# A change to a kernel

A Trainium2 kernel in raw Bass. Each change is traced through the code before it is run; then its result is given, and at the end why.

## The inputs

From the reference program:

~~~python
D_MODEL = 1024
BATCH = 1
SEQ = 256
DEPTH = 1
HEAD_DIM = 64
MIX_WIDTH = D_MODEL
ATT_HEADS = 8
GDN_HEADS = 8
ATT_WIDTH = ATT_HEADS * HEAD_DIM
GDN_WIDTH = GDN_HEADS * HEAD_DIM
MOBA_BLOCK = 256
MOBA_TOPK = 3
MOBA_QCHUNK = 32
GDN_CHUNK = 64
CONV_WIDTH = 4
D_FF = 4 * D_MODEL
REL_BUCKETS = 32
REL_MAX_EXACT = 16
REL_MAX_DIST = 128
EPS = 1e-6
IN_SIZES = [ATT_WIDTH, ATT_WIDTH, ATT_WIDTH, 3 * GDN_WIDTH, GDN_WIDTH, GDN_HEADS, GDN_HEADS]
IN_COLS = sum(IN_SIZES)
CONV_WIDTH_2 = D_MODEL
CONV_K = 3
RET_HEADS = 4
RET_QK_DIM = D_MODEL // RET_HEADS
RET_V_DIM = 2 * RET_QK_DIM
RET_QK = RET_HEADS * RET_QK_DIM
RET_V = RET_HEADS * RET_V_DIM
CHUNK = 128
ROPE_BASE = 10000.0
D_FF_2 = -(-8 * D_MODEL // (3 * 256)) * 256
IN_SIZES_2 = (CONV_WIDTH_2, CONV_WIDTH_2, CONV_WIDTH_2, RET_QK, RET_QK, RET_V, RET_V, D_MODEL, D_MODEL)
N_IN = sum(IN_SIZES_2)
_drawn_inputs = setup_inputs
def setup_inputs(seed=0):
    out = dict(first_inputs(seed))
    for name, value in second_inputs(seed + 1).items():
        if name != "x":
            out[name + "_2"] = value
    return out
def setup_inputs(seed=0):
    import zlib
    import numpy as np
    out = dict(_drawn_inputs(seed))
    spreads = {}
    factors = {'g_ret_2': 6.306, 'g_ffn_2': 3.732}
    for name, (base, spread) in spreads.items():
        noise = np.random.default_rng([zlib.crc32(name.encode()), seed]).standard_normal(out[name].shape)
        drawn = base * np.exp(spread * noise) if base else spread * noise
        out[name] = __import__('jax').numpy.asarray(drawn.astype(out[name].dtype))
    for name, factor in factors.items():
        out[name] = (out[name] * factor).astype(out[name].dtype)
    return out
~~~

## The kernel

This version passes the check below. Parts that the changes do not touch are left out, as marked.

~~~python
import math
from contextlib import ExitStack
import numpy as np
import concourse.bass as bass
from concourse import mybir
F32 = mybir.dt.float32
FR = mybir.dt.float32r
ALU = mybir.AluOpType
ACT = mybir.ActivationFunctionType
AXX = mybir.AxisListType.X
EPS = 1e-6
S = 256
D = 1024
RR = 3
HR = 4
# ... lines 16 to 117 left out
        self.sem, self.at, self.strict = sem, {}, False
    def begin(self, e):
        self.e, self.n, self.met, self.arrivals = e, 0, {}, {}
    def tick(self, *names):
        self.n += 1
        for name in names:
            self.at[name] = self.n
        return 1
    def mark(self, name):
        self.at[name] = self.n
    def wait_ge(self, by, name):
        value = by.at[name] if self.strict else by.at.get(name, 1)
        if value and self.met.get(by, 0) < value:
            self.met[by] = value
            self.e.wait_ge(by.sem, value)
    def wait_dma(self, sem, value=16):
# ... lines 134 to 149 left out
def halves(a):
    return a.rearrange("p (a s) -> p a s", a=2)
# ... lines 152 to 157 left out
def memory(nc, top):
    M = Memory()
    def sb(stack, name, shape, dt=F32):
        return stack.enter_context(nc.sbuf_tensor("t_" + name, shape, dt))
    M.banks = top.enter_context(nc.psum_tensor("banks", [128, 8, 512], F32))
    M.bank = [M.banks[:, i, :] for i in range(8)]
    M.raw = sb(top, "raw", [128, RR, U])
    M.wh = sb(top, "wh", [128, HR, U], FR)
    M.wl = sb(top, "wl", [128, HR, U], FR)
    M.hx = sb(top, "hx", [128, 8, 2, S], FR)
    M.hh, M.hl = M.hx[:, :, 0, :], M.hx[:, :, 1, :]
    M.x = sb(top, "x", [128, 2, D])
    M.xt = sb(top, "xt", [128, 2, D])
    M.ident = sb(top, "ident", [128, 128])
    M.small = sb(top, "small", [128, 256])
    st = M.st = sb(top, "st", [128, 128])
    M.half = sb(top, "half", [128, 128])
    hold = sb(top, "hold", [128, 2048])
    M.wbc = hold[:, 0:1024]
    M.junk, M.junk2 = hold[:, 1024:1536], hold[:, 1536:2048]
    M.ms, M.mp, M.part, M.xpart = st[:, 0:2], st[:, 2:4], st[:, 4:8], st[:, 8:12]
    M.lg, M.sp = st[:, 16:24], st[:, 24:32]
    M.mv, M.rs = st[:, 40:44].rearrange("p (n w) -> p n w", w=2), st[:, 44:46]
# ... lines 181 to 185 left out
        M.dU = sb(p1, "dU", [128, 16, 128])
        M.AT = hold[:].rearrange("p (s n) -> p s n", n=128)
# ... lines 188 to 191 left out
        M.ng8 = kb[:, 0, 0:384]
        M.X = cin1[:, 0:2048].rearrange("p (s n) -> p s n", s=16)
        M.sq = cin1[:, 0:2048]
        M.zz = cin1[:, 2048:3072].rearrange("p (t n) -> p t n", t=2)
        M.XT = M.xt[:].rearrange("p t (s n) -> p (t s) n", n=128)
        M.kT = cout1[:, 0:1024].rearrange("p (j s) -> p j s", j=4)
        M.kq = cout1[:, 1024:3072].rearrange("p (j c w n) -> p j c w n", j=4, c=2, w=2)
        M.kd = tm[:, 0, 0:512]
        M.triu, M.nstrict, M.ones, M.near, M.same, delta, M.cap = (tab[:, i, :] for i in range(7))
        M.delta = delta[:, 0:BASE]
        M.oh = cout1[0:32, 0:384]
        M.ng = cout1[0:8, 512:896]
        M.rb = cout1[0:32, 1024:1032]
        M.rrow = cout1[0:8, 1280:1664]
        M.ab = M.dU[:, 0:2, :].rearrange("p a n -> p (a n)")
        M.sa, M.eb = (gs[:, i:i + 16].rearrange("p (c h) -> p c h", c=2) for i in (0, 16))
        M.sa1, M.eb1, M.sn = gs[:, 0:16], gs[:, 16:32], gs[:, 32:48]
        M.ea, M.beta, M.graw, M.gcum = gs[:, 48:56], gs[:, 56:72], gs[:, 72:88], gs[:, 88:104]
        M.eg, M.kdx, M.rn, M.so = gs[:, 104:120], gs[:, 120:136], gs[:, 136:168], gs[:, 176:192]
        M.ab_ = M.ng8[:, 0:128].rearrange("p (s i) -> p s i", i=BASE)
        M.xc = M.ng8[:, 128:256].rearrange("p (s i) -> p s i", i=BASE)
        M.pr = M.ng8[:, 256:384].rearrange("p (s i) -> p s i", i=BASE)
        M.co = M.sq[:, 1024:2048]
        U0 = kb[:].rearrange("p c (s n) -> p (c s) n", n=128)
        U1 = M.kT.rearrange("p j (s n) -> p (j s) n", n=128)
        M.Ug = (U0[:, 0:4, :], U0[:, 4:8, :], U1[:, 0:4, :], U1[:, 4:8, :])
        M.zt = cout1[:, 0:1024].rearrange("p (c n) -> p c n", c=2)
        M.vn, M.S1 = tm[:, 1, 0:512], tm[:, 1, 512:768]
        M.o_all = M.sq[:, 0:1024].rearrange("p (c n) -> p c n", c=2)
        M.qs, M.r1 = M.sq[:, 1024:1536], M.sq[:, 1536:2048]
        M.osq = kb[:].rearrange("p c n -> p (c n)")
# ... lines 223 to 230 left out
        M.up = sb(p2, "up", [128, 2, 512])
        M.tail = sb(p2, "tail", [128, 2, 512])
        M.rl = sb(p2, "rl", [128, 2, 512])
        M.sqb = sb(p2, "sqb", [128, 2, 512])
        M.mh = sb(p2, "mh", [128, 6, S], FR)
        M.ml = sb(p2, "ml", [128, 6, S], FR)
    with ExitStack() as p3:
        M.ya = sb(p3, "ya", [128, 2, D])
        M.Dm = sb(p3, "Dm", [128, 4, 512])
        M.vv = sb(p3, "vv", [128, 2, 512])
# ... lines 241 to 251 left out
        M.gt = sb(p3, "gt", [128, 4, S])
        M.rt = sb(p3, "rt", [128, 2, 512])
        M.ry = sb(p3, "ry", [128, 4, S])
        M.rh = sb(p3, "rh", [128, 4, S], FR)
        M.rlo = sb(p3, "rlo", [128, 4, S], FR)
        M.sg = sb(p3, "sg", [128, 2, 2, 512])
        M.gh = sb(p3, "gh", [128, 8, S], FR)
        M.gl_ = sb(p3, "gl_", [128, 8, S], FR)
        M.bn = sb(p3, "bn", [128, 2, 8])
    with ExitStack() as p4:
        M.gl = sb(p4, "gl", [128, 2, 512])
        M.gsum = sb(p4, "gsum", [128, 2, 512])
        M.usum = sb(p4, "usum", [128, 2, 512])
        M.gtail = sb(p4, "gtail", [128, 2, 512])
        M.utail = sb(p4, "utail", [128, 2, 512])
        M.fh = sb(p4, "fh", [128, 4, S], FR)
        M.fl = sb(p4, "fl", [128, 4, S], FR)
    return M
def build(nc, A, out):
    with ExitStack() as top:
        M = memory(nc, top)
        PE, AC, DV, PO = (Line(top.enter_context(nc.semaphore(n + "_done"))) for n in ("pe", "act", "dve", "pool"))
# ... lines 274 to 278 left out
        at = {}
        H, W = (M.hh, M.hl), (M.wh, M.wl)
        bank, st, gs, tab, ident = M.bank, M.st, M.gs, M.tab, M.ident
        acc = [[0, 1], [2, 3]]
        TAPS = [("tap", a, 3) for a in range(8)]
        def par(name):
            a, w = SM[name]
            return M.small[:, a:a + w]
        def tensor(e):
            q = PE
            q.begin(e)
            free, turn, unit = [None] * 8, [0], [0]
            def take(tile, b=None):
                if b is None:
                    b = 4 + turn[0] % 4
                    turn[0] += 1
                at[tile] = b
                return b
            def opened(b):
                if free[b]:
                    q.wait_ge(*free[b])
            def drain(b, by, name):
                free[b] = (by, name)
            def next_unit():
                i = unit[0]
                unit[0] += 1
                return i
            def all_of(by, name):
                return lambda k: q.wait_ge(by, name)
            def transpose(o, i):
                q.wait_dma(LD["ident"])
                return e.transpose(o, i, ident[:])
            def b_unit(tile, arrived, by, name, kind="B", k_outer=False, mid=None):
                b, i = take(tile), next_unit()
                assert PLAN[i][0] == kind, (i, PLAN[i], tile)
                h = i % HR
                nt = 1 if kind == "Z" else 2
                q.wait_ge(DV, ("lo", i))
                opened(b)
# ... lines 318 to 321 left out
                for n_, (c, k) in enumerate(order):
                    arrived(k)
                    for n, (w, a) in enumerate(((0, 0), (0, 1), (1, 0))):
                        if k_outer:
                            first, last = n_ == 0 and n == 0, n_ == len(order) - 1 and n == 2
                        else:
                            first, last = k == 0 and n == 0, k == 7 and n == 2
                        m = e.matmul(bank[b][:, c * S:c * S + S],
                                     W[w][:, h, k * 128 * nt + c * 128:k * 128 * nt + c * 128 + 128],
                                     H[a][:, k, :], start=first, stop=last, skip_group_check=k_outer)
                        if n_ == len(order) - 1 and n == 2:
                            m.then_inc(q.sem, q.tick(tile, ("unit", i)))
                    if mid and n_ == 7:
                        mid()
                drain(b, by, name)
            def wide_unit(tile, arrived, by, name, mid=None):
                turn[0] += turn[0] % 2
                b, i = take(tile), next_unit()
                take((tile, 1))
                assert PLAN[i][0] == "B" and b % 2 == 0, (i, PLAN[i], tile)
                h = i % HR
                q.wait_ge(DV, ("lo", i))
                opened(b)
                opened(b + 1)
                for k in range(8):
                    arrived(k)
                    for w in range(2):
                        for c in range(2):
                            wk = slice(k * 256 + c * 128, k * 256 + c * 128 + 128)
                            if w == 0:
                                e.matmul(bank[b + c], M.wh[:, h, wk], M.hx[:, k, :, :].rearrange("p a s -> p (a s)"),
                                         start=k == 0, stop=False)
                            else:
                                m = e.matmul(bank[b + c][:, 0:S], M.wl[:, h, wk], M.hh[:, k, :], start=False,
# ... lines 356 to 362 stand in the diff
            def a_unit(kind, name, act, arrived, ks, outs, first, last, hooks={}):
                i = next_unit()
                assert PLAN[i][0] == kind, (i, PLAN[i], name)
                h = i % HR
                q.wait_ge(DV, ("lo", i))
                nk, ncb = len(ks), len(outs[0])
                if last:
                    order = [(t, kk) for t in range(2) for kk in range(nk)]
                else:
                    order = [(t, kk) for kk in range(nk) for t in range(2)]
                met = set()
                for n_, (t, kk) in enumerate(order):
                    arrived(ks[kk])
                    if first and t not in met:
                        met.add(t)
                        for b in outs[t]:
                            opened(b)
                    for n, (a, w) in enumerate(((0, 0), (0, 1), (1, 0))):
                        for c in range(ncb):
                            m = e.matmul(bank[outs[t][c]][:], act[a][:, ks[kk], t * 128:t * 128 + 128],
                                         W[w][:, h, kk * 512 * ncb + c * 512:kk * 512 * ncb + c * 512 + 512],
                                         start=first and kk == 0 and n == 0, stop=last and kk == nk - 1 and n == 2)
                            if n == 2 and c == ncb - 1 and kk == nk - 1:
# ... lines 386 to 392 stand in the diff
                q.wait_ge(DV, ("lo", i0))
                for t in range(2):
                    steps = [(0, kk, n, c) for kk in range(2) for n in range(3) for c in range(2)]
                    steps += [(1, kk, n, c) for c in range(2) for kk in range(2) for n in range(3)]
                    for n_, (u, kk, n, c) in enumerate(steps):
                        if t == 0 and n_ == 12:
# ... lines 399 to 404 stand in the diff
                        m = e.matmul(bank[outs[t][c]][:], act[a][:, k, t * 128:t * 128 + 128],
                                     W[w][:, (i0 + u) % HR, kk * 1024 + c * 512:kk * 1024 + c * 512 + 512],
                                     start=False, stop=u == 1 and kk == 1 and n == 2)
                        if kk == 1 and n == 2 and u == 1:
                            m.then_inc(q.sem, q.tick((name, t, c), *[("unit", i0 + 1)] * (t * c)))
                        elif kk == 1 and n == 2 and c == 1:
                            m.then_inc(q.sem, q.tick(*[("unit", i0)] * t))
            def c_block(name, arrived, drains, mid=None, banks=(None, None)):
                outs = [[take((name, t), banks[t])] for t in range(2)]
                a_unit("C", (name, "first"), H, arrived, range(0, 4), outs, True, False)
                if mid:
                    mid()
                a_unit("C", name, H, arrived, range(4, 8), outs, False, True)
                for t in range(2):
                    drain(outs[t][0], *drains[t])
            def turn_x(g):
                bs = [take(("turn", g, p)) for p in range(4)]
                for b in bs:
                    opened(b)
                for t in range(2):
                    for p, b in enumerate(bs):
                        for kk in range(2):
                            k = 2 * p + kk
                            q.wait_ge((DV, AC)[p // 2], ("xn", g, t, p // 2))
                            m = transpose(bank[b][:, kk * S + t * 128:kk * S + t * 128 + 128],
                                          M.xt[:, t, k * 128:k * 128 + 128])
                            if kk == 1 and t == 1:
                                m.then_inc(q.sem, q.tick(("turn", g, p)))
                for p, b in enumerate(bs):
                    drain(b, DV, ("xl", g, 2 * p + 1))
            def between(g, drains):
                i0 = next_unit()
                next_unit()
                assert PLAN[i0][0] == PLAN[i0 + 1][0] == "C"
                for t in range(2):
                    bs = [take(("turn", g, t, 0), 2 * t), take(("turn", g, t, 1), 2 * t + 1),
                          take(("turn", g, t, 2)), take(("turn", g, t, 3))]
                    for p, b in enumerate(bs):
                        opened(b)
                        for kk in range(2):
                            q.wait_ge((DV, AC)[p // 2], ("xn", g, t, p // 2))
                            m = transpose(bank[b][:, kk * 128:kk * 128 + 128],
                                          M.xt[:, t, (2 * p + kk) * 128:(2 * p + kk) * 128 + 128])
                            if kk == 1:
                                m.then_inc(q.sem, q.tick(("turn", g, t, p)))
                    for p, b in enumerate(bs):
                        drain(b, DV, ("xl", g, t, 2 * p + 1))
                    bo = take(("first", g, t))
                    opened(bo)
                    for k in range(8):
                        q.wait_ge(DV, ("lo", i0 + k // 4))
                        for n, (a, w) in enumerate(((0, 0), (0, 1), (1, 0))):
                            q.wait_ge(DV, ("xl", g, t, k))
                            m = e.matmul(bank[bo][:], H[a][:, k, t * 128:t * 128 + 128],
                                         W[w][:, (i0 + k // 4) % HR, (k % 4) * 512:(k % 4) * 512 + 512],
                                         start=k == 0 and n == 0, stop=k == 7 and n == 2)
                            if n == 2 and k == 3:
                                m.then_inc(q.sem, q.tick(*[("unit", i0)] * t))
                            elif n == 2 and k == 7:
                                m.then_inc(q.sem, q.tick(("first", g, t), *[("unit", i0 + 1)] * t))
                    drain(bo, *drains[t])
# ... lines 466 to 472 left out
            x_in = lambda k: q.wait_ge(DV, ("xl", "in", k))
# ... lines 474 to 534 left out
                         start=True, stop=True).then_inc(q.sem, q.tick(("S", h)))
# ... lines 536 to 716 left out
            a_pair("mix", H, lambda k, t: q.wait_ge(DV, ("yl", t)), (4, 5, 6, 7), acc, lambda: turn_y(1))
            for t in range(2):
                for c in range(2):
                    drain(2 * t + c, DV, ("m", "mlp", t, c))
            between("mlp", [(AC, ("up", t)) for t in range(2)])
            x_mlp = lambda k: q.wait_ge(DV, ("xl", "mlp", 1, k))
# ... lines 723 to 738 left out
            a_pair("mlp", (M.mh, M.ml), lambda k, t: q.wait_ge(DV, ("ml", 14 if k // 2 == 14 % 3 else 15)),
# ... lines 740 to 745 left out
            x_mix2 = lambda k: q.wait_ge(DV, ("xl", "mix2", 1, k))
# ... lines 747 to 778 left out
            def turn_merged(cb):
                for p in (2 * cb, 2 * cb + 1):
                    b = take(("mt", p))
                    opened(b)
                    for t in range(2):
                        for kk in range(2):
                            k = 2 * p + kk
                            q.wait_ge(DV, ("mg", t, cb))
                            m = transpose(bank[b][:, kk * S + t * 128:kk * S + t * 128 + 128],
                                          M.xt[:, t, k * 128:k * 128 + 128])
                    m.then_inc(q.sem, q.tick(("mt", p)))
                    drain(b, DV, ("mgl", p))
            def sigmoid_block(which, cb, mid=None):
                c_block(("sg", which, cb), x_mix2, [(AC, ("sg", which, cb, t)) for t in range(2)], mid)
            for h in range(4):
# ... lines 794 to 798 left out
                bs = [take(("rv", h, n)) for n in range(2)]
                for n, b in enumerate(bs):
                    opened(b)
# ... lines 802 to 811 left out
                else:
                    for k in range(2):
                        a_unit("A", ("wr", h, k), (M.rh, M.rlo), lambda k: q.wait_ge(DV, ("rlo", h - 1, k // 2)),
                               (2 * k, 2 * k + 1), acc, h == 1 and k == 0, False)
                for u in range(2):
                    b = take(("rtt", h, u))
                    opened(b)
# ... lines 819 to 826 left out
                    sigmoid_block(1, 0)
            for k in range(2):
                a_unit("A", ("wr", 4, k), (M.rh, M.rlo), lambda k: q.wait_ge(DV, ("rlo", 3, k // 2)),
                       (2 * k, 2 * k + 1), acc, False, k == 1)
            for t in range(2):
                drain(2 * t, DV, ("mg0", t))
                drain(2 * t + 1, AC, ("yr1", t))
            sigmoid_block(1, 1, lambda: turn_merged(0))
            merged = lambda k, t=0: q.wait_ge(DV, ("mgl", k // 2))
# ... lines 836 to 851 stand in the diff
                           all_of(DV, ("fl", i - 1)), (0, 1), acc, i == 1, False)
            a_pair("ff", (M.fh, M.fl), lambda k, t: q.wait_ge(DV, ("fl", 9 if k // 2 else 10)), (2, 3, 0, 1), acc)
            assert unit[0] == len(PLAN)
        def scalar(e):
            q = AC
            q.begin(e)
            done, unit = [0], [0]
            def hi(upto):
                while done[0] < min(upto + 1, len(PLAN)):
                    i = done[0]
                    done[0] += 1
                    r, h = i % RR, i % HR
                    n = 1024 if PLAN[i][0] == "Z" else U
                    q.wait_dma(raw_in[r], 16 * (i // RR + 1))
                    if i >= HR:
                        q.wait_ge(PE, ("unit", i - HR))
                    e.copy(M.wh[:, h, 0:n], M.raw[:, r, 0:n]).then_inc(q.sem, q.tick(("hi", i)))
            def next_unit():
                hi(unit[0] + AHEAD)
                unit[0] += 1
            def square_of(a, o, name):
                q.wait_ge(q, "junk")
                e.activation(M.junk, a, ACT.Square, scale=1.0 / 32, accum_out=o).then_inc(q.sem, q.tick(name, "junk"))
            q.at["junk"] = 0
            def norm_x(g, t):
                for c in range(2):
                    q.wait_ge(DV, ("add", g, t, c))
                    square_of(M.x[:, t, cols(c)], M.xpart[:, 2 * t + c:2 * t + c + 1], ("xsq", g, t, c))
            def scale_x(g, t):
                q.wait_ge(PO, ("rstd", g, t))
                e.activation(M.xt[:, t, cols(1)], M.x[:, t, cols(1)], ACT.Copy,
                             scale=M.ms[:, t:t + 1]).then_inc(q.sem, q.tick(("xn", g, t, 1)))
            def turn_x(g, w):
                for k in range(8):
                    b = at["turn", g, k // 2]
                    q.wait_dma(LD["small"])
                    q.wait_ge(PE, ("turn", g, k // 2))
# ... lines 889 to 901 stand in the diff
                                     ACT.Copy, scale=w[:, k:k + 1]).then_inc(q.sem, q.tick(("xh", g, t, k)))
                    if t == 1:
                        hi(unit[0] + 3)
                        unit[0] += 2
                for t in range(2):
                    q.wait_ge(PE, ("first", g, t))
                    e.copy(dst[:, t, :], bank[at["first", g, t]][:]).then_inc(q.sem, q.tick(taken(t)))
            e.dma_start(ident[:], A["ident"]).then_inc(LD["ident"], 16)
            e.dma_start(M.small[:, 0:NSM], A["small"]).then_inc(LD["small"], 16)
            for t in range(2):
                q.wait_dma(LD[f"x{t}"])
                square_of(M.x[:, t, cols(1)], M.xpart[:, 2 * t + 1:2 * t + 2], ("xsq", "in", t, 1))
                scale_x("in", t)
            hi(0)
            turn_x("in", par("pre_mix"))
# ... lines 917 to 919 left out
            cw = par("conv1").rearrange("p (a k) -> p a k", k=4)
# ... lines 921 to 935 left out
            for u in range(6):
# ... lines 937 to 941 left out
                e.copy(M.cin[:, 2 * u:2 * u + 2, 3:], halves(bank[at["conv", u]][:])).then_inc(
# ... lines 943 to 947 left out
                for i in range(2):
                    a = 2 * u + i
                    e.activation(M.cout[:, a, :], M.cin[:, a, 0:S], ACT.Copy,
                                 scale=cw[:, a, 0:1]).then_inc(q.sem, q.tick(("tap", a, 0)))
                if u == 0:
# ... lines 953 to 955 left out
                    e.activation(M.eb1, M.eb1, ACT.Exp, scale=-1.0).then_inc(q.sem, q.tick("eb1"))
                    q.wait_dma(LD["small"])
                    e.activation(M.ea, par("A_log"), ACT.Exp).then_inc(q.sem, q.tick("ea"))
# ... lines 959 to 971 left out
            def qk(u):
                next_unit()
                q.wait_ge(PE, ("qk", u))
                e.activation((M.qT, M.kTa)[u // 2][:, 2 * (u % 2):2 * (u % 2) + 2, :], halves(bank[at["qk", u]][:]),
                             ACT.Copy, scale=(0.125, 1.0)[u // 2]).then_inc(q.sem, q.tick(("qk", u)))
# ... lines 977 to 1004 left out
            def att_out(h):
                if h % 2:
                    q.wait_ge(PE, ("PV", h))
                    q.wait_ge(PE, "w_in read")
                    e.copy(M.hh[:, h // 2, :], bank[3][:, 0:256]).then_inc(q.sem, q.tick(("oh", h // 2)))
# ... lines 1010 to 1057 left out
            def gated_norm(c, name):
                q.wait_ge(DV, name)
                e.activation(M.osq[:, c * 512:c * 512 + 512], M.o_all[:, c, :], ACT.Square,
                             scale=0.125).then_inc(q.sem, q.tick(("osq", c)))
            def turn_y(c):
                q.wait_ge(PE, ("ty", c))
                e.copy(M.hh[:, 4:8, c * 128:c * 128 + 128], quarters(bank[at["ty", c]][:])).then_inc(
# ... lines 1065 to 1076 left out
            def tail(i):
# ... lines 1078 to 1081 left out
                e.copy(halves(M.tail[:, q_, :]), both(M.banks, at["f", i], 1)).then_inc(q.sem, q.tick(("tail", i)))
# ... lines 1083 to 1108 left out
            for i in range(4):
# ... lines 1110 to 1113 left out
                e.copy(M.gcv[:, i % 2], halves(bank[at["xc", i]][:])).then_inc(q.sem, q.tick(("gcv", i)))
# ... lines 1115 to 1136 left out
            def sigmoid_block(which, cb, slot, mid=None):
                next_unit()
                if mid:
                    mid()
# ... lines 1141 to 1147 left out
            for h in range(4):
# ... lines 1149 to 1155 left out
                for u in range(2):
# ... lines 1157 to 1161 left out
                    e.activation(M.gt[:, 2 * u:2 * u + 2, :], halves(bank[at["g", h, u]][:]), ACT.Silu).then_inc(
# ... lines 1163 to 1182 left out
                e.copy(M.rt[:, t, :], bank[2 * t + 1][:]).then_inc(q.sem, q.tick(("yr1", t)))
            def turn_merged(cb):
                for p in (2 * cb, 2 * cb + 1):
                    q.wait_ge(PE, ("mt", p))
                    e.copy(M.gh[:, 2 * p:2 * p + 2, :], halves(bank[at["mt", p]][:])).then_inc(
                        q.sem, q.tick(("mgh", p)))
            sigmoid_block(1, 1, 1, lambda: turn_merged(0))
            next_unit()
            turn_merged(1)
# ... lines 1192 to 1201 stand in the diff
            for i in range(11):
                q_ = i % 2
                next_unit()
                q.wait_ge(PE, ("fg", i))
                if i >= 2:
                    q.wait_ge(DV, ("fl", i - 2))
                e.copy(halves(M.gtail[:, q_, :]), both(M.banks, at["fg", i], 1)).then_inc(q.sem, q.tick(("gtail", i)))
                q.wait_ge(DV, ("gsum", i))
                e.activation(M.gl[:, q_, :], M.gsum[:, q_, :], ACT.Silu).then_inc(q.sem, q.tick(("gl", i)))
                next_unit()
                q.wait_ge(PE, ("fu", i))
                e.copy(halves(M.utail[:, q_, :]), both(M.banks, at["fu", i], 1)).then_inc(q.sem, q.tick(("utail", i)))
# ... lines 1214 to 1225 left out
        def vector(e):
            q = DV
            q.begin(e)
            done, unit = [0], [0]
            def lo(upto):
                while done[0] < min(upto + 1, len(PLAN)):
                    i = done[0]
                    done[0] += 1
                    r, h = i % RR, i % HR
# ... lines 1235 to 1237 left out
                    e.tensor_tensor(M.wl[:, h, 0:n], M.raw[:, r, 0:n], M.wh[:, h, 0:n].bitcast(F32),
                                    ALU.subtract).then_inc(q.sem, q.tick(("lo", i)))
            def next_unit():
                lo(unit[0] + AHEAD)
                unit[0] += 1
# ... lines 1243 to 1248 left out
            def stt(o, a, s, b, op0, op1, *names):
                return e.scalar_tensor_tensor(out=o, in0=a, scalar=s, in1=b, op0=op0,
                                              op1=op1).then_inc(q.sem, q.tick(*names))
            def norm_x(g, t):
                q.wait_ge(AC, ("xsq", g, t, 1))
                stt(M.ms[:, t:t + 1], M.xpart[:, 2 * t:2 * t + 1], EPS, M.xpart[:, 2 * t + 1:2 * t + 2], ALU.add,
                    ALU.add, ("ms", g, t))
            def scale_x(g, t):
                q.wait_ge(PO, ("rstd", g, t))
                ts(M.xt[:, t, cols(0)], M.x[:, t, cols(0)], M.ms[:, t:t + 1], None, ALU.mult, None, ("xn", g, t, 0))
            def turn_x(g, w):
                for k in range(8):
                    b = at["turn", g, k // 2]
                    q.wait_dma(LD["small"])
# ... lines 1263 to 1289 stand in the diff
                        lo(unit[0] + 3)
                        unit[0] += 2
            for t in range(2):
                q.wait_dma(LD[f"x{t}"])
                if t:
                    q.wait_ge(q, ("xsq", "in", 0, 0))
                e.scalar_tensor_tensor(out=M.junk2, in0=M.x[:, t, cols(0)], scalar=1.0 / 1024, in1=M.x[:, t, cols(0)],
                                       op0=ALU.mult, op1=ALU.mult, accum_out=M.xpart[:, 2 * t:2 * t + 1]).then_inc(
                                           q.sem, q.tick(("xsq", "in", t, 0)))
                q.wait_ge(q, ("xsq", "in", t, 0))
                norm_x("in", t)
                scale_x("in", t)
            lo(0)
            turn_x("in", par("pre_mix"))
            q.wait_ge(PE, "bias")
            q.wait_dma(LD["neg"])
            tt(M.rrow, bank[at["bias"]][0:8, 0:384], M.ng, ALU.add, "row")
            next_unit()
            cw = par("conv1").rearrange("p (a k) -> p a k", k=4)
            rq, rk = (M.rn.rearrange("p (c w h) -> p c w h", c=2, w=2)[:, :, w, :] for w in range(2))
            for u in range(6):
                next_unit()
                if u == 5:
# ... lines 1313 to 1315 left out
                    e.tensor_reduce(M.rn, heads(M.sq), AXX, ALU.add).then_inc(q.sem, q.tick("rn0"))
                    q.wait_ge(q, "rn0")
                    ts(rq, rq, EPS, 64.0, ALU.add, ALU.mult, "rn1")
                    ts(rk, rk, EPS, None, ALU.add, None, "rn1")
                for k in range(1, 4):
                    for i in range(2):
                        a = 2 * u + i
                        q.wait_ge(AC if k == 1 else q, ("tap", a, k - 1))
                        stt(M.cout[:, a, :], M.cin[:, a, k:k + S], cw[:, a, k:k + 1], M.cout[:, a, :], ALU.mult,
                            ALU.add, ("tap", a, k))
                if u == 0:
                    q.wait_ge(PE, "gates")
                    pv = halves(bank[at["gates"]][:, 0:256])
                    tt(M.sa, pv[:, :, 112:120], rep(par("dt_bias"), 2), ALU.add, "sa")
                    e.tensor_copy(M.eb, pv[:, :, 120:128]).then_inc(q.sem, q.tick("eb"))
                    q.wait_ge(q, "sa")
                    stt(M.sn, M.sa1, -1.0, M.sa1, ALU.mult, ALU.min, "sn0")
                    q.wait_ge(AC, "eb1")
                    ts(M.eb1, M.eb1, 1.0, None, ALU.add, None, "eb2")
# ... lines 1335 to 1337 left out
                    stt(M.sn, M.sa1, 0.0, M.sn, ALU.max, ALU.add, "sn3")
                    q.wait_ge(q, "sn3")
                    q.wait_ge(AC, "ea")
                    stt(M.graw.rearrange("p (c h) -> p c h", c=2), M.sn.rearrange("p (c h) -> p c h", c=2), -1.0,
# ... lines 1342 to 1468 left out
            for which, dst in enumerate((M.r1, M.qs)):
# ... lines 1470 to 1473 left out
                if which == 0:
                    q.wait_ge(q, ("onto", 0, 1))
                    q.wait_ge(PO, ("vb", 1))
                    tt(M.r1, M.tm[:, 1, 1024:1536], M.r1, ALU.subtract, "r1")
            def gated_norm(c):
                o, so = M.o_all[:, c, :], M.so[:, c * 8:c * 8 + 8]
                q.wait_ge(AC, ("osq", c))
                e.tensor_reduce(so, heads(M.osq[:, c * 512:c * 512 + 512]), AXX, ALU.add).then_inc(
                    q.sem, q.tick(("so0", c)))
                q.wait_ge(q, ("so0", c))
                ts(so, so, EPS, None, ALU.add, None, ("so1", c))
# ... lines 1485 to 1489 left out
            def turn_y(c):
                ts_ = slice(c * 128, c * 128 + 128)
                q.wait_ge(AC, ("yh", c))
                tt(M.hl[:, 4:8, ts_], quarters(bank[at["ty", c]][:]), M.hh[:, 4:8, ts_].bitcast(F32), ALU.subtract,
# ... lines 1494 to 1496 left out
            lo(unit[0] + AHEAD)
# ... lines 1498 to 1500 left out
            tt(M.o_all[:, 1, :], bank[at["o1"]][:], M.qs, ALU.add, "o1")
# ... lines 1502 to 1506 left out
            between("mlp", par("pre_mlp"), LD["post_mix"])
            q.mark("mlp")
            def square(i):
                q_, r = i % 2, i % 3
                rl = halves(M.rl[:, q_, :])
# ... lines 1512 to 1514 left out
                else:
                    q.wait_ge(AC, ("tail", i))
                    tt(rl, both(M.banks, at["f", i], 0), halves(M.tail[:, q_, :]), ALU.add, ("fs", i))
                q.wait_ge(q, ("fs", i))
                if i >= 2:
                    q.wait_ge(AC, ("mh", i - 2))
                stt(M.sqb[:, q_, :], M.rl[:, q_, :], 0.0, M.rl[:, q_, :], ALU.max, ALU.mult, ("sqb", i))
                q.wait_ge(q, ("sqb", i))
                q.wait_ge(AC, ("mh", i))
                if i >= 3:
                    q.wait_ge(PE, (("down", i - 3), 1))
# ... lines 1526 to 1534 stand in the diff
            next_unit()
            next_unit()
            between("mix2", par("g_mix"), LD["post_mlp"])
            q.mark("mix2")
            q.wait_ge(PE, "mix2")
            q.wait_ge(AC, "mix2")
            cw2 = par("conv2").rearrange("p (a k) -> p a k", k=3)
            def log_decays():
                dec = M.small[:, SM["dec_f"][0]:SM["dec_f"][0] + 8]
                ts(M.lg, dec, -1.0, None, ALU.mult, None, "lg0")
                q.wait_ge(q, "lg0")
                stt(M.sp, M.lg, -1.0, M.lg, ALU.mult, ALU.min, "sp0")
                q.wait_ge(AC, "sp2")
                stt(M.sp, M.lg, 0.0, M.sp, ALU.max, ALU.add, "sp3")
                q.wait_ge(q, "sp3")
                ts(M.lg, M.sp, -1.0, None, ALU.mult, None, "lg")
            for i in range(4):
# ... lines 1552 to 1557 left out
                tt(M.uc[:, s, :, 1:S + 1], halves(bank[at["gc", i]][:]), M.gcv[:, s], ALU.mult, ("uc", i))
                for k in range(3):
                    for a in range(2):
# ... lines 1561 to 1566 left out
                        else:
                            q.wait_ge(q, ("cv", i, a, k - 1))
                            stt(M.cv[:, s, a, :], M.uc[:, s, a, k:k + S], w[:, k:k + 1], M.cv[:, s, a, :], ALU.mult,
                                ALU.add, ("cv", i, a, k))
# ... lines 1571 to 1573 left out
                tt(M.cv[:, s], M.cv[:, s], halves(bank[at["gb", i]][:]), ALU.mult, ("cvg", i))
                q.wait_ge(AC, ("cyh", i))
                tt(M.yl[:, 2 * i:2 * i + 2, :], M.cv[:, s], M.yh[:, 2 * i:2 * i + 2, :].bitcast(F32), ALU.subtract,
# ... lines 1577 to 1583 left out
                stt(M.Dm[:, i, :], M.dist[:, 1, :], M.lg[:, 4 + i:5 + i], M.Dm[:, i, :], ALU.mult, ALU.add, ("D1", i))
            def rotate(h, w):
                next_unit()
                v = halves(bank[at["rot", h, w]][:])
# ... lines 1588 to 1617 left out
            for h in range(4):
# ... lines 1619 to 1632 left out
                ts(M.rs, M.mv[:, :, 1], EPS, None, ALU.add, None, ("rs", h))
                for n in range(2):
# ... lines 1635 to 1637 left out
                    ts(M.rt[:, n, :], bank[at["rv", h, n]][:], M.mv[:, n, 0:1], M.rs[:, n:n + 1], ALU.subtract,
# ... lines 1639 to 1650 left out
                for u in range(2):
                    q.wait_ge(PE, ("rtt", h, u))
                    q.wait_ge(PO, ("gt", h, 3))
                    tt(M.ry[:, 2 * u:2 * u + 2, :], halves(bank[at["rtt", h, u]][:]), M.gt[:, 2 * u:2 * u + 2, :],
# ... lines 1655 to 1658 left out
                    tt(M.rlo[:, 2 * u:2 * u + 2, :], M.ry[:, 2 * u:2 * u + 2, :],
                       M.rh[:, 2 * u:2 * u + 2, :].bitcast(F32), ALU.subtract, ("rlo", h, u))
# ... lines 1661 to 1664 left out
            for t in range(2):
                m = M.xt[:, t, 0:512]
# ... lines 1667 to 1670 left out
                tt(m, m, M.ya[:, t, 0:512], ALU.add, ("mg", t, 0))
            def turn_merged(cb):
                for p in (2 * cb, 2 * cb + 1):
                    q.wait_ge(AC, ("mgh", p))
                    tt(M.gl_[:, 2 * p:2 * p + 2, :], halves(bank[at["mt", p]][:]),
                       M.gh[:, 2 * p:2 * p + 2, :].bitcast(F32), ALU.subtract, ("mgl", p))
            sigmoid_block(lambda: turn_merged(0))
            for t in range(2):
                m = M.xt[:, t, 512:1024]
                q.wait_ge(AC, ("sg", 1, 1, t))
                tt(m, M.rt[:, t, :], M.sg[:, 1, t, :], ALU.mult, ("mg1", t))
                q.wait_ge(q, ("mg1", t))
                tt(m, m, M.ya[:, t, 512:1024], ALU.add, ("mg", t, 1))
            next_unit()
            turn_merged(1)
# ... lines 1686 to 1701 stand in the diff
            for i in range(11):
                s = i % 2
                next_unit()
                q.wait_ge(AC, ("gtail", i))
                tt(halves(M.gsum[:, s, :]), both(M.banks, at["fg", i], 0), halves(M.gtail[:, s, :]), ALU.add,
                   ("gsum", i))
                next_unit()
                q.wait_ge(AC, ("utail", i))
                tt(halves(M.usum[:, s, :]), both(M.banks, at["fu", i], 0), halves(M.utail[:, s, :]), ALU.add,
                   ("usum", i))
                q.wait_ge(q, ("usum", i))
                q.wait_ge(AC, ("gl", i))
                tt(M.gl[:, s, :], M.gl[:, s, :], M.usum[:, s, :], ALU.mult, ("gu", i))
                q.wait_ge(AC, ("fh", i))
                tt(M.fl[:, 2 * s:2 * s + 2, :].rearrange("p a s -> p (a s)"), M.gl[:, s, :],
                   M.fh[:, 2 * s:2 * s + 2, :].rearrange("p a s -> p (a s)").bitcast(F32), ALU.subtract, ("fl", i))
# ... lines 1718 to 1721 left out
            for t in range(2):
                add_back("out", "ff", t)
                norm_x("out", t)
                for c in range(2):
                    q.wait_ge(PO, ("rstd", "out", t))
                    q.wait_dma(LD["g_final"])
                    stt(M.xt[:, t, cols(c)], M.x[:, t, cols(c)], M.ms[:, t:t + 1], M.wbc[:, cols(c)], ALU.mult,
                        ALU.mult, ("out", t, c))
            assert done[0] == len(PLAN)
        def gpsimd(e):
# ... lines 1732 to 1789 left out
            def between(g):
                for t in range(2):
                    q.wait_ge(DV, ("mp", g, t))
                    root(M.mp[:, t:t + 1], ("post", g, t))
                    rstd(g, t)
            between("mlp")
            q.wait_ge(DV, "mlp")
# ... lines 1797 to 1823 left out
            for by in (PE, AC, DV):
                q.wait_ge(by, "ffn")
# ... lines 1826 to 1828 left out
        def sync(e):
# ... lines 1830 to 1832 left out
            def weights(i):
                r = i % RR
                if i >= RR:
                    q.wait_ge(DV, ("lo", i - RR))
# ... lines 1837 to 1843 left out
            for t in range(2):
                for c in range(2):
                    q.wait_ge(DV, ("out", t, c))
                    e.dma_start(out[t * 128:t * 128 + 128, cols(c)], M.xt[:, t, cols(c)]).then_inc(s_out, 16)
            q.wait_dma(s_out, 64)
        for engine in (tensor, scalar, vector, gpsimd):
# ... lines 1850 to 1902 left out
~~~

## The check

Each version is built for the chip and then run in the instruction-level simulator with its race detector on. The run must end, and the outputs must be finite and agree with the reference within bounds. A version can fail by a data race, a semaphore race, a deadlock, NaN or inf, wrong values, a read of memory that it has not written, or a refusal by the build. The simulator fills memory that was never written with NaN and refuses most reads of bytes that still belong to an earlier tile.

## Change 1, to the kernel above

~~~diff
--- before.py
+++ after.py
@@ -356,7 +356,7 @@
                                              stop=k == 7)
                     if k == 7:
                         m.then_inc(q.sem, q.tick(tile, ("unit", i)))
-                    if mid and k == 3:
+                    if mid and k == 1:
                         mid()
                 drain(b, by, name)
                 drain(b + 1, by, name)
@@ -386,7 +386,7 @@
                                 m.then_inc(q.sem, q.tick((name, t), *[("unit", i)] * t))
                     if n_ in hooks:
                         hooks[n_]()
-            def a_pair(name, act, arrived, ks, outs, mid=None):
+            def a_pair(name, act, arrived, ks, outs, mid=None, late=None):
                 i0 = next_unit()
                 next_unit()
                 assert PLAN[i0][0] == PLAN[i0 + 1][0] == "A"
@@ -399,6 +399,8 @@
                             q.wait_ge(DV, ("lo", i0 + 1))
                             if mid:
                                 mid()
+                        if t == 1 and n_ == 18 and late:
+                            late()
                         k = ks[2 * u + kk]
                         a, w = ((0, 0), (0, 1), (1, 0))[n]
                         arrived(k, t)
@@ -836,16 +838,52 @@
             a_unit("A", ("wo", 0), (M.gh, M.gl_), merged, (0, 1), acc, True, False)
             turn_merged(1)
             a_unit("A", ("wo", 1), (M.gh, M.gl_), merged, (2, 3), acc, False, False)
-            a_pair("wo", (M.gh, M.gl_), merged, (4, 5, 6, 7), acc)
+            def turn_tile(t):
+                for b in (2 * t, 2 * t + 1):
+                    take(("turn", "ffn", t, b % 2), b)
+                    drain(b, DV, ("add", "ffn", t, b % 2))
+                    opened(b)
+                    for kk in range(4):
+                        q.wait_ge((DV, AC)[b % 2], ("xn", "ffn", t, b % 2))
+                        k = 4 * (b % 2) + kk
+                        m = transpose(bank[b][:, kk * 128:kk * 128 + 128], M.xt[:, t, k * 128:k * 128 + 128])
+                        if kk % 2:
+                            m.then_inc(q.sem, q.tick(("turn", "ffn", t, k // 2)))
+                    drain(b, DV, ("xl", "ffn", t, 4 * (b % 2) + 3))
+            a_pair("wo", (M.gh, M.gl_), merged, (4, 5, 6, 7), acc, late=lambda: turn_tile(0))
+            pairs = []
+            for tile in (("fg", 0), ("fu", 0)):
+                turn[0] += turn[0] % 2
+                b, i = take(tile), next_unit()
+                take((tile, 1))
+                pairs.append((tile, b, i))
             for t in range(2):
-                for c in range(2):
-                    drain(2 * t + c, DV, ("add", "ffn", t, c))
-            turn_x("ffn")
+                ts_ = slice(t * 128, t * 128 + 128)
+                for tile, b, i in pairs:
+                    h = i % HR
+                    if t == 0:
+                        q.wait_ge(DV, ("lo", i))
+                        opened(b)
+                        opened(b + 1)
+                    for k in range(8):
+                        q.wait_ge(DV, ("xl", "ffn", t, k))
+                        for c in range(2):
+                            wk = slice(k * 256 + c * 128, k * 256 + c * 128 + 128)
+                            o = halves(bank[b + c])[:, :, ts_]
+                            e.matmul(o, M.wh[:, h, wk], M.hx[:, k, :, ts_], start=k == 0, stop=False)
+                            m = e.matmul(o[:, 0, :], M.wl[:, h, wk], M.hh[:, k, ts_], start=False, stop=k == 7)
+                        if t == 0 and k == 3 and tile[0] == "fu":
+                            turn_tile(1)
+                    m.then_inc(q.sem, q.tick(*[tile, ("unit", i)] * t))
+                    if t:
+                        drain(b, DV, (("gsum", "usum")[tile[0] == "fu"], 0))
+                        drain(b + 1, DV, (("gsum", "usum")[tile[0] == "fu"], 0))
             q.mark("ffn")
-            x_ffn = lambda k: q.wait_ge(DV, ("xl", "ffn", k))
+            x_ffn = lambda k: q.wait_ge(DV, ("xl", "ffn", 1, k))
             for i in range(11):
-                wide_unit(("fg", i), x_ffn, DV, ("gsum", i))
-                wide_unit(("fu", i), x_ffn, DV, ("usum", i))
+                if i:
+                    wide_unit(("fg", i), x_ffn, DV, ("gsum", i))
+                    wide_unit(("fu", i), x_ffn, DV, ("usum", i))
                 if 1 <= i < 10:
                     r = 2 * ((i - 1) % 2)
                     a_unit("A", ("fdown", i - 1), (M.fh[:, r:r + 2, :], M.fl[:, r:r + 2, :]),
@@ -889,13 +927,17 @@
                     e.activation(M.hh[:, k, :], bank[b][:, k % 2 * S:k % 2 * S + S], ACT.Copy,
                                  scale=w[:, k:k + 1]).then_inc(q.sem, q.tick(("xh", g, k)))
             def between(g, w, taken, dst):
+                def squares(t, c):
+                    q.wait_ge(PE, (("mix" if g == "mlp" else "mlp"), t, c))
+                    square_of(bank[2 * t + c][:], M.part[:, 2 * t + c:2 * t + c + 1], ("psq", g, t, c))
+                squares(0, 0)
+                squares(0, 1)
                 for t in range(2):
-                    for c in range(2):
-                        q.wait_ge(PE, (("mix" if g == "mlp" else "mlp"), t, c))
-                        square_of(bank[2 * t + c][:], M.part[:, 2 * t + c:2 * t + c + 1], ("psq", g, t, c))
                     norm_x(g, t)
                     scale_x(g, t)
                     for k in range(8):
+                        if t == 0 and k in (2, 4):
+                            squares(1, k // 2 - 1)
                         b = at["turn", g, t, k // 2]
                         q.wait_ge(PE, ("turn", g, t, k // 2))
                         e.activation(M.hh[:, k, t * 128:t * 128 + 128], bank[b][:, k % 2 * 128:k % 2 * 128 + 128],
@@ -1192,10 +1234,15 @@
             next_unit()
             next_unit()
             next_unit()
+            w = par("g_ffn")
             for t in range(2):
                 norm_x("ffn", t)
                 scale_x("ffn", t)
-            turn_x("ffn", par("g_ffn"))
+                for k in range(8):
+                    q.wait_ge(PE, ("turn", "ffn", t, k // 2))
+                    e.activation(M.hh[:, k, t * 128:t * 128 + 128],
+                                 bank[2 * t + k // 4][:, k % 4 * 128:k % 4 * 128 + 128], ACT.Copy,
+                                 scale=w[:, k:k + 1]).then_inc(q.sem, q.tick(("xh", "ffn", t, k)))
             q.mark("ffn")
             for by in (PE, DV, PO):
                 q.wait_ge(by, "ffn")
@@ -1263,27 +1310,39 @@
                     q.wait_ge(AC, ("xh", g, k // 2 * 2 + 1))
                     stt(M.hl[:, k, :], bank[b][:, k % 2 * S:k % 2 * S + S], w[:, k:k + 1], M.hh[:, k, :].bitcast(F32),
                         ALU.mult, ALU.subtract, ("xl", g, k))
-            def post_half(g, t, arrived):
+            def products(g, t, arrived):
                 for c in range(2):
-                    q.wait_ge(AC, ("psq", g, t, c))
-                    if c == 1:
-                        stt(M.mp[:, t:t + 1], M.part[:, 2 * t:2 * t + 1], EPS, M.part[:, 2 * t + 1:2 * t + 2],
-                            ALU.add, ALU.add, ("mp", g, t))
+                    if t == 0:
+                        q.wait_ge(AC, ("psq", g, t, c))
+                        if c == 1:
+                            mean_square(g, t)
+                    else:
+                        q.wait_ge(PE, (("mix" if g == "mlp" else "mlp"), t, c))
                     q.wait_dma(arrived)
                     tt(M.xt[:, t, cols(c)], bank[2 * t + c][:], M.wbc[:, cols(c)], ALU.mult, ("m", g, t, c))
+            def mean_square(g, t):
+                q.wait_ge(AC, ("psq", g, t, 1))
+                stt(M.mp[:, t:t + 1], M.part[:, 2 * t:2 * t + 1], EPS, M.part[:, 2 * t + 1:2 * t + 2],
+                    ALU.add, ALU.add, ("mp", g, t))
+            def post_half(g, t):
                 for c in range(2):
                     q.wait_ge(PO, ("post", g, t))
                     q.wait_ge(q, ("m", g, t, c))
                     stt(M.x[:, t, cols(c)], M.xt[:, t, cols(c)], M.mp[:, t:t + 1], M.x[:, t, cols(c)], ALU.mult,
                         ALU.add, ("add", g, t, c))
             def between(g, w, arrived):
+                products(g, 0, arrived)
                 for t in range(2):
-                    post_half(g, t, arrived)
+                    post_half(g, t)
                     norm_x(g, t)
                     scale_x(g, t)
+                    if t == 0:
+                        products(g, 1, arrived)
                     for k in range(8):
+                        if t == 0 and k == 5:
+                            mean_square(g, 1)
                         b = at["turn", g, t, k // 2]
-                        q.wait_ge(AC, ("xh", g, t, k // 2 * 2 + 1))
+                        q.wait_ge(AC, ("xh", g, t, k))
                         stt(M.hl[:, k, t * 128:t * 128 + 128], bank[b][:, k % 2 * 128:k % 2 * 128 + 128], w[:, k:k + 1],
                             M.hh[:, k, t * 128:t * 128 + 128].bitcast(F32), ALU.mult, ALU.subtract, ("xl", g, t, k))
                     if t == 1:
@@ -1526,9 +1585,10 @@
                 tt(M.ml[:, 2 * r:2 * r + 2, :].rearrange("p a s -> p (a s)"), M.sqb[:, q_, :],
                    M.mh[:, 2 * r:2 * r + 2, :].rearrange("p a s -> p (a s)").bitcast(F32), ALU.subtract, ("ml", i))
             for i in range(2, 16):
-                next_unit()
                 if i == 2:
                     square(0)
+                next_unit()
+                if i == 2:
                     square(1)
                 square(i)
                 next_unit()
@@ -1686,16 +1746,27 @@
             next_unit()
             next_unit()
             next_unit()
-            def add_back(g, name, t):
+            def add_back(g, name, t, between=None):
                 for c in range(2):
                     d = M.x[:, t, cols(c)]
                     q.wait_ge(PE, (name, t, c))
                     tt(d, d, bank[2 * t + c][:], ALU.add, ("add", g, t, c))
+                    if between and c == 0:
+                        between()
+            w = par("g_ffn")
+            def trailing(t, ks):
+                for k in ks:
+                    q.wait_ge(AC, ("xh", "ffn", t, k))
+                    stt(M.hl[:, k, t * 128:t * 128 + 128], bank[2 * t + k // 4][:, k % 4 * 128:k % 4 * 128 + 128],
+                        w[:, k:k + 1], M.hh[:, k, t * 128:t * 128 + 128].bitcast(F32), ALU.mult, ALU.subtract,
+                        ("xl", "ffn", t, k))
             for t in range(2):
-                add_back("ffn", "wo", t)
+                add_back("ffn", "wo", t, (lambda: trailing(0, range(0, 4))) if t else None)
+                if t:
+                    trailing(0, range(4, 8))
                 norm_x("ffn", t)
                 scale_x("ffn", t)
-            turn_x("ffn", par("g_ffn"))
+            trailing(1, range(8))
             q.mark("ffn")
             for by in (PE, AC, PO):
                 q.wait_ge(by, "ffn")
~~~

### Trace

1. The hunks in order.
 - `wide_unit`: `mid` moves from k == 3 to k == 1.
 - `a_pair`: gains `late`, called at t == 1, n_ == 18.
 - Tensor, FFN: `turn_tile(t)` transposes into banks 2t and 2t+1, four per bank. The first `fg` and `fu` units are split by row tile t, and `x_ffn` takes the name `("xl","ffn",1,k)`.
 - Scalar `between`: squares of tile 1 move into tile 0's k loop.
 - Scalar FFN: `xh` is made per t and k from banks 2t + k//4.
 - Vector `between`: `products(g,1)` waits on PE only, `mean_square` is separate, and `xl` waits `xh` k instead of the odd k of the pair.
 - Vector MLP: `square(0)` goes before `next_unit`.
 - Vector FFN: `trailing` is interleaved with `add_back`.

2. `mid` at k == 1. Its callers among the wide units are left out, so nothing is concluded there.

3. `late` at n_ == 18. In t = 1, u = 0 ends at n_ = 11, where `("unit", i0)` is ticked. The u = 1, c = 0 steps are 12 to 17, so `("wo",1,0)` is ticked at 17. `turn_tile(0)` therefore runs with both already issued. Is a deadlock possible?
 - Vector runs add 0,0 and 0,1, then norm and scale of tile 0, then add 1,0, which needs `("wo",1,0)`. It then runs `trailing(0, 0..3)`, which needs Scalar `xh`, which needs PE turn 0.
 - PE in `turn_tile(0)` needs only `add` 0 and `xn` 0. No cycle forms here.
 - `("wo",1,1)` follows on PE with no further Vector need, then add 1,1 and `trailing(0, 4..7)` proceed.

4. Weight lookahead. `AHEAD` is not printed. The passing `between` needs `lo` of i0 + 1 in its t = 0 work before Vector can finish t = 1, so AHEAD is at least 2. The explicit `lo(unit[0] + 3)` has work to do only if AHEAD is below 4. With 2 or 3, the last `next_unit` before the FFN norm asks for at most i0 + 4, which waits for unit i0, ticked at n_ = 11. `lo` of `fu` 0 is i0 + 3 and is covered before `add_back`. The lookahead does not block.

5. `turn_tile(1)` sits inside `fu` t = 0 at k == 3. It needs add 1 and `xn` 1. Vector reaches `xn` 1 after `trailing(0)`, and Scalar after its eight tile-0 copies. Neither waits for `fu`. This closes.

6. Split `fg`/`fu` arithmetic. Are the columns right? `halves(bank)[:, :, ts_]` is [128, 2, 128] and matches `M.hx[:, k, :, ts_]`; the `wl` product goes to half 0 only, as in `wide_unit`. For t = 1, `start=k == 0` clears the written bits of the whole bank, by the Trainium skill's PSUM page, but not the data. Tile 0 is complete by then, so its sums stay. Tile 1's columns overwrite at k = 0 and then add. The values are right, and the ticks of `tile` and `unit` occur at t = 1 after the last matmul.

7. `between`, `products(g,1)`. Could PE overwrite banks 2 and 3 before Scalar's squares of tile 1, now that `m` no longer waits `psq`? PE's tile-1 transposes wait `("xn", g, 1, 0)` from Vector. That follows `rstd`, `ms`, `add`, `post`, `mp`, and `mean_square`, which waits `("psq", g, 1, 1)`. Both squares are done by then, so the bytes are safe.

8. Same place, by bank. Scalar's `squares(1, 0)` reads bank 2 after `PE (mix, 1, 0)`. Vector's product reads bank 2 after the same tick. Before, `q.wait_ge(AC, ("psq", g, t, c))` stood in front of every product; for t = 1 it is gone. No printed wait orders these two reads. The Trainium skill's PSUM page says that ScalarE and VectorE in one bank and quadrant at once raise a collision, reads against reads included.

9. The `xl` wait. For k = 0 Vector reads columns 0 to 127 of a bank after `xh` 0, while Scalar may read columns 128 to 255 of the same bank for k = 1. The old `k // 2 * 2 + 1` held Vector until Scalar had left the bank. This is a second unordered pair by bank.

10. `turn_tile` against Scalar. For t = 0, bank 0: kk = 0 and 1 write columns 0 to 255, then `if kk % 2: m.then_inc(... ("turn","ffn",t,k // 2))`. Scalar waits `("turn","ffn",0,0)` and reads bank 0 columns 0 to 127. PE meanwhile writes kk = 2 and 3 into columns 256 to 511 of bank 0. Does a line hold PE? Its only wait in the loop is `xn`, already met. Nothing orders the TensorE write with the ScalarE read. The printed `turn_x`, `between` and `turn_merged` tick only after the bank's last transpose. The bytes are disjoint, but the bank and all four quadrants are shared. `trailing` then reads the bank beside Scalar's next `xh`, a further pair.

11. Remaining places. `M.hl` and `M.hh` FFN columns have their earlier PE readers ahead of the turn tick. The final `fdown` opens banks 0 to 3 on `xl` 3 and 7, each of which follows the matching `xh`. `square(0)` before `next_unit` needs no weights beyond those that `lo(unit[0] + 3)` made. All new operands are fp32 or float32r in SBUF or PSUM on engines that reach them.

12. Weighing. Schedule, values and byte ordering hold. Three sets of accesses share a PSUM bank between engines with no order: step 8 and step 9 are reads against reads, and step 10 is a TensorE write against a ScalarE read. The earliest in program order is in the MLP `between`; the strongest is `turn_tile`. The doubt is whether the detector judges by bank or only by bytes. The forecast is a data race as a PSUM bank conflict.

Verdict before the run: it fails with a data race (chance of passing: 40 in 100).

### Result

The version failed with a data race.

~~~text
PsumBankConflict: PSUM bank conflict (core 0): Activation READ(banks) and the earlier DVE READ(banks) both use PSUM bank 2, partitions 0-31, and nothing orders them: the earlier instruction is DVE instruction #245 and engine Activation is only synchronized with DVE instructions through #244.
Prior Instruction I-1950 : DVE TensorTensor wait:S[pe_done]>=136 out=[dt.float32@t_xt_set+1024:[[2048, 128], [1, 512]]] in=[dt.float32@banks_set+1024:[[4096, 128], [1, 512]], dt.float32@t_hold_set:[[2048, 128], [1, 512]]] op=AluOpType.mult  update:S[dve_done]++1
Current Instruction I-808 : ACT Activation wait:S[act_done]>=156 out=[dt.float32@t_hold_set+1024:[[2048, 128], [1, 512]], dt.float32@t_st_set+6:[[128, 128], [1, 1]]] in=[dt.float32@banks_set+1024:[[4096, 128], [1, 512]], 0, 0.03125, 0] func=ActivationFunctionType.Square  update:S[act_done]++1
~~~

## Trying a fix

Step 8 found it: Scalar's Square I-808 and Vector's product I-1950, DVE #245, read bank 2; Scalar reaches only #244. `squares` for tile 1 must follow `m`, keeping `products` free of `psq`. Steps 9 and 10 show the same slip in both `xh` waits and `turn_tile`'s tick.

~~~diff
--- before.py
+++ after.py
@@ -848,6 +848,6 @@
                         k = 4 * (b % 2) + kk
                         m = transpose(bank[b][:, kk * 128:kk * 128 + 128], M.xt[:, t, k * 128:k * 128 + 128])
-                        if kk % 2:
-                            m.then_inc(q.sem, q.tick(("turn", "ffn", t, k // 2)))
+                        if kk == 3:
+                            m.then_inc(q.sem, q.tick(("turn", "ffn", t, k // 2 - 1), ("turn", "ffn", t, k // 2)))
                     drain(b, DV, ("xl", "ffn", t, 4 * (b % 2) + 3))
             a_pair("wo", (M.gh, M.gl_), merged, (4, 5, 6, 7), acc, late=lambda: turn_tile(0))
@@ -929,4 +929,6 @@
             def between(g, w, taken, dst):
                 def squares(t, c):
+                    if t:
+                        q.wait_ge(DV, ("m", g, t, c))
                     q.wait_ge(PE, (("mix" if g == "mlp" else "mlp"), t, c))
                     square_of(bank[2 * t + c][:], M.part[:, 2 * t + c:2 * t + c + 1], ("psq", g, t, c))
@@ -1343,5 +1345,5 @@
                             mean_square(g, 1)
                         b = at["turn", g, t, k // 2]
-                        q.wait_ge(AC, ("xh", g, t, k))
+                        q.wait_ge(AC, ("xh", g, t, k // 2 * 2 + 1))
                         stt(M.hl[:, k, t * 128:t * 128 + 128], bank[b][:, k % 2 * 128:k % 2 * 128 + 128], w[:, k:k + 1],
                             M.hh[:, k, t * 128:t * 128 + 128].bitcast(F32), ALU.mult, ALU.subtract, ("xl", g, t, k))
@@ -1757,5 +1759,5 @@
             def trailing(t, ks):
                 for k in ks:
-                    q.wait_ge(AC, ("xh", "ffn", t, k))
+                    q.wait_ge(AC, ("xh", "ffn", t, k // 4 * 4 + 3))
                     stt(M.hl[:, k, t * 128:t * 128 + 128], bank[2 * t + k // 4][:, k % 4 * 128:k % 4 * 128 + 128],
                         w[:, k:k + 1], M.hh[:, k, t * 128:t * 128 + 128].bitcast(F32), ALU.mult, ALU.subtract,
~~~

Each shared bank now passes whole: product before square for tile 1, both `xh` before `xl`, and in the FFN four transposes, four `xh`, then `trailing`. Vector issues `products(g, 1)` before any wait on tile 0's `xh`, so the new Scalar wait forms no cycle. The moved `mid`, with callers left out, the earlier `square(0)` and the split groups in one bank remain risks, since the run stopped before the later phases. Passing is more likely than not. Chance of passing: 72 in 100.

The patched version passed the check.

The run confirms the four edits together under the check; the patched version was not run on a chip. Only the reported pair was seen to fail, so the `xh` and `turn_tile` edits are not proven singly. The patch cures the fault by ordering accesses that share a bank. It gives up overlap within a bank: in the FFN, Scalar's first `xh` waits for four transposes, and `trailing` for four `xh`. In `between`, the `xl` wait is back to the passing kernel's, for both `xh` of the bank. The rest of the change stays.

## Why change 1 failed

The passing kernel's `post_half` put `q.wait_ge(AC, ("psq", g, t, c))` before each product. That wait ordered Vector's read of the bank after Scalar's square; the change keeps it for t == 0 only.

The deciding rule stands in the message and in the Trainium skill's PSUM page: two engines in one bank and quadrant conflict, reads against reads included. On a chip, overlapping reads raise PSUM_COLLISION and mostly return wrong data, so harm is possible there; not run.

The trace in hindsight. Step 8 decided it. One detail of step 11 is false: `opened` runs only in the `fdown` unit with `i == 1`, the first one, not the final one; the waits it names are right. One detail of step 10 is false too: `xn` is not the only wait in the loop, since `transpose` also calls `q.wait_dma(LD["ident"])`. Earlier transposes on PE already passed that wait, so it does not hold PE and the step's conclusion stands.

The result settles step 12's doubt: the detector judges by bank, and objects to two reads. Steps 9 and 10 went unreported; the message names one pair only, and whether they too would be flagged was not run. The patched version has neither.

Step 2 left the callers of `mid` open, and step 4 reasoned around an unprinted `AHEAD`. The patched version keeps the moved `mid`, the early `square(0)` and the split `fg` and `fu` groups, and passes with them.

To carry over. When a change lets a second engine read a PSUM tile on the producer's tick instead of after the first reader, look for a wait that still orders the two engines by bank and quadrant, even though both only read. The same holds where one of them writes, and where they touch different columns of the bank.
